# A change to a kernel

A Trainium2 kernel in raw Bass. Each change is traced through the code before it is run; then its result is given, and at the end why.

## The inputs

From the reference program:

~~~python
D_MODEL = 1024
BATCH = 1
SEQ = 128
DEPTH = 2
DEC_BATCH = 1
DEC_SEQ = 512
PAST_LEN = 128
GRID_W = 64
N_HEADS = 16
N_KV_HEADS = 4
HEAD_DIM = D_MODEL // N_HEADS
Q_W = N_HEADS * HEAD_DIM
KV_W = N_KV_HEADS * HEAD_DIM
AXIS_DIM = HEAD_DIM // 2
ROPE_THETA = 10000.0
Q_BLOCK = 128
D_CONV = D_MODEL // 2
CONV_K = 31
N_EXPERTS = 16
N_GROUPS = 4
EXPERTS_PER_GROUP = N_EXPERTS // N_GROUPS
TOP_K = 2
D_EXPERT = D_MODEL // 4
IN_W = Q_W + 2 * KV_W + 2 * D_CONV + 2 * D_MODEL
EPS = 1e-6
kernel_name = "hybrid_prefix_diffusion_gqa_conformer_moe_step"
_drawn_inputs = setup_inputs
def setup_inputs(seed: int = 0) -> dict:
    key = jax.random.key(seed)
    ks = jax.random.split(key, 32)
    f32 = jnp.float32
    def nrm(k, shape, scale):
        return jax.random.normal(k, shape, f32) * scale
    D = D_MODEL
    return {
        'x_prompt': nrm(ks[0], (BATCH, SEQ, D), 1.0),
        'x_sample': nrm(ks[1], (DEC_BATCH, DEC_SEQ, D), 1.0),
        'cache_k': nrm(ks[2], (DEC_BATCH, DEPTH, PAST_LEN, N_KV_HEADS, HEAD_DIM), 1.0),
        'cache_v': nrm(ks[3], (DEC_BATCH, DEPTH, PAST_LEN, N_KV_HEADS, HEAD_DIM), 1.0),
        'c': nrm(ks[4], (DEC_BATCH, D), 1.0),
        'c_ctx': nrm(ks[5], (D,), 1.0),
        'norm1_g': 1.0 + nrm(ks[6], (DEPTH, D), 0.02),
        'w_ada': nrm(ks[7], (DEPTH, D, 6 * D), 0.5 * D ** -0.5),
        'b_ada': nrm(ks[8], (DEPTH, 6 * D), 0.02),
        'w_in': nrm(ks[9], (DEPTH, D, IN_W), D ** -0.5),
        'q_norm_g': 1.0 + nrm(ks[10], (DEPTH, HEAD_DIM), 0.02),
        'k_norm_g': 1.0 + nrm(ks[11], (DEPTH, HEAD_DIM), 0.02),
        'w_attn_o': nrm(ks[12], (DEPTH, Q_W, D), Q_W ** -0.5),
        'conv_w': nrm(ks[13], (DEPTH, CONV_K, D_CONV), CONV_K ** -0.5),
        'conv_b': nrm(ks[14], (DEPTH, D_CONV), 0.02),
        'conv_ln_g': 1.0 + nrm(ks[15], (DEPTH, D_CONV), 0.02),
        'conv_ln_b': nrm(ks[16], (DEPTH, D_CONV), 0.02),
        'w_conv_o': nrm(ks[17], (DEPTH, D_CONV, D), D_CONV ** -0.5),
        'w_out': nrm(ks[18], (DEPTH, D, D), D ** -0.5),
        'norm2_g': 1.0 + nrm(ks[19], (DEPTH, D), 0.02),
        'w_router': nrm(ks[20], (D, N_EXPERTS), D ** -0.5),
        'router_bias': nrm(ks[21], (N_EXPERTS,), 0.01),
        'w_gate': nrm(ks[22], (DEPTH, N_EXPERTS, D, D_EXPERT), D ** -0.5),
        'w_up': nrm(ks[23], (DEPTH, N_EXPERTS, D, D_EXPERT), D ** -0.5),
        'w_down': nrm(ks[24], (DEPTH, N_EXPERTS, D_EXPERT, D), D_EXPERT ** -0.5),
        'final_norm_g': 1.0 + nrm(ks[25], (D,), 0.02),
    }
def setup_inputs(seed=0):
    import zlib
    import numpy as np
    out = dict(_drawn_inputs(seed))
    spreads = {}
    factors = {'cache_k': 3.371,
     'cache_v': 2.797,
     'q_norm_g': 3.439,
     'conv_ln_g': 3.364,
     'conv_ln_b': 6.157,
     'final_norm_g': 2.795}
    for name, (base, spread) in spreads.items():
        noise = np.random.default_rng([zlib.crc32(name.encode()), seed]).standard_normal(out[name].shape)
        drawn = base * np.exp(spread * noise) if base else spread * noise
        out[name] = __import__('jax').numpy.asarray(drawn.astype(out[name].dtype))
    for name, factor in factors.items():
        out[name] = (out[name] * factor).astype(out[name].dtype)
    return out
~~~

## The kernel

This version passes the check below. Parts that the changes do not touch are left out, as marked.

~~~python
# ... lines 1 to 3 stand in the diff
from concourse import mybir
F32, F32R = mybir.dt.float32, mybir.dt.float32r
U32, I32 = mybir.dt.uint32, mybir.dt.int32
ALU, ACT, AX = mybir.AluOpType, mybir.ActivationFunctionType, mybir.AxisListType
P = 128
D = 1024
DEPTH = 2
KC = D // P
LT, NT = 4, 5
NLAT, NTOK = LT * P, NT * P
HALF = NTOK // 2
NH, NKV, DH = 16, 4, 64
# ... lines 16 to 21 left out
UNIT = 2048
# ... lines 23 to 32 left out
N_QKV, N_GLU, N_ADA, N_GATE, N_CO, N_OUT = 6, 4, 24, 16, 4, 4
U_QKV = 0
U_GLU = U_QKV + N_QKV
U_ADA = U_GLU + N_GLU
U_GATE = U_ADA + N_ADA
U_CO = U_GATE + N_GATE
U_OUT = U_CO + N_CO
U_MOE = U_OUT + N_OUT
N_UNITS = U_MOE + 3 * (NE - 1)
GATE_UP_DOWN = [(1, 0), (1, 1)]
# ... lines 43 to 45 left out
UNIT_OF = {ek: U_MOE + i for i, ek in enumerate(GATE_UP_DOWN)}
MODW = 4 * 512
NJ = MODW // 512
MOD_ORDER = (1, 2, 0)
ADA_HEADS = N_ADA // 2
# ... lines 51 to 54 left out
        self.count = {"before": {}, "layer": {}, "after": {}}
# ... lines 56 to 60 left out
        self.count[self.section][sem] = n
# ... lines 62 to 74 left out
        before = self.known.count["before"].get(sem, 0)
        per = self.known.count["layer"].get(sem, 0)
# ... lines 77 to 87 left out
        self.led, self.sems, self.l, self.steps = ledger, sems, None, 0
    def at(self, *event, previous=False):
        if self.led.known is None:
            return self.sems("uncounted"), 1
        sem, value = self.led.value(event, self.l, previous)
        return self.sems(sem), value
    def up(self, sem, *event, by=1):
        self.led.raised(sem, event or None, by)
        return self.sems(sem), by
# ... lines 97 to 101 left out
    def filled(self, name):
        return self.up(f"psum_full{self.bank(name)}", "filled", name)
# ... lines 104 to 109 left out
def _build(nc, io, out, ledger, ctx):
    semd = {}
    def sems(name):
        if name not in semd:
            semd[name] = ctx.enter_context(nc.semaphore(name))
        return semd[name]
    base = (nc.sbuf_base + 63) // 64 * 64
    KB = 1024
    R_RAW = base
    R_W = R_RAW + 16 * KB
    R_Q = R_W + 32 * KB
    R_U = R_Q + 20 * KB
    R_A = R_U + 40 * KB
# ... lines 123 to 125 left out
    def at(name, shape, dt, offset):
        return nc.alloc_sbuf_tensor_at(name, shape, dt, offset=offset)
# ... lines 128 to 133 left out
    raw = at("raw", [P, 2, UNIT], F32, R_RAW)
    raw_x = [at(f"raw_x{i}", [P, UNIT], F32, R_A + (68 + 8 * i) * KB) for i in range(2)]
    w_hi = at("w_hi", [P, 2, UNIT], F32R, R_W)
    w_lo = at("w_lo", [P, 2, UNIT], F32R, R_W + 16 * KB)
    wx_hi = at("wx_hi", [P, 2, UNIT], F32R, R_A)
    wx_lo = at("wx_lo", [P, 2, UNIT], F32R, R_A + 16 * KB)
    rows1 = at("rows1", [P, 2, 2, D], F32, R_A + 24 * KB)
    um = at("um", [P, 2, D], F32, R_A + 40 * KB)
    h_cur = at("h_cur", [P, NT, D], F32, R_Q)
    xn = at("xn", [P, NT, D], F32, R_U)
    u_hi = at("u_hi", [P, KC, NTOK], F32R, R_U)
    u_lo = at("u_lo", [P, KC, NTOK], F32R, R_U + 20 * KB)
    q_tok = at("q_tok", [P, NT, QW], F32, R_Q)
# ... lines 147 to 153 stand in the diff
    kr = at("kr", [P, 6, KVW], F32, R_A + 41 * KB)
    vr = at("vr", [P, 6, KVW], F32, R_A + 47 * KB)
    sq = at("sq", [P, D], F32, R_A + 61 * KB)
    rot = at("rot", [P, D], F32, R_A + 65 * KB)
    glu = at("glu", [P, CCH, CW], F32, R_G)
    sgb = at("sgb", [P, 2, NTOK], F32, R_A + 53 * KB)
    o_hi = at("o_hi", [P, KC, NTOK], F32R, R_A)
    o_lo = at("o_lo", [P, KC, NTOK], F32R, R_A + 20 * KB)
    sgc = at("sgc", [P, KC, NTOK], F32, R_A + 40 * KB)
    cv = at("cv", [P, CCH, CO], F32, R_A + 60 * KB)
    sga = at("sga", [P, NTOK], F32, R_A + 60 * KB + 10752)
# ... lines 165 to 210 left out
    ident = const("ident", [P, P])
# ... lines 212 to 215 left out
    cosr = const("cosr", [P, LT, DH])
    sinr = const("sinr", [P, LT, DH])
    rq = at("rq", [P, 2, LT, DH], F32, R_A + 69 * KB)
    rk = at("rk", [P, 2, LT, DH], F32, R_A + 71 * KB)
    gq = const("gq", [P, 2, DH])
# ... lines 221 to 227 stand in the diff
    lnb = const("lnb", [P, CCH])
    ssq = const("ssq", [P, 8])
    std = const("std", [P, 8])
    rstd = const("rstd", [P, 8])
    hss = const("hss", [P, NT, NH + NKV])
    hrs = const("hrs", [P, NT, NH + NKV])
    nmax = const("nmax", [P, 2, LT])
    rsum = const("rsum", [P, 2, LT])
# ... lines 236 to 294 left out
    ps = ctx.enter_context(nc.psum_tensor("ps", [P, 8, 512], F32))
    def dram(name, shape, dt=F32):
        return nc.dram_tensor(name, shape, dt, kind="Internal").ap()
    mod_d = dram("mod_d", (2, 6 * D))
# ... lines 299 to 325 left out
    def w_of(n, hi):
        if n in (U_QKV + 2, U_QKV + 3):
            return (wx_lo, wx_hi)[hi][:, n % 2, :]
        return (w_lo, w_hi)[hi][:, n % 2, :]
# ... lines 330 to 333 left out
    def _(eng):
        T = Counts(ledger, sems)
        last = {}
        def fill(name, bank=None):
            b = fills.take(name, bank)
            if b in last:
                eng.wait_ge(*T.at("drained", last[b]))
            last[b] = name
            return b
        mm = nc.tensor.matmul
        def ada(g, k, src, ready):
            b = fill(("ada", g), 7) if k == 0 else fills.of["ada", g]
            eng.wait_ge(*ready)
            for j in range(NJ):
                ins = mm(ps[32 * j:32 * j + 32, b, :], cs[:, k, :], src[:, j * 512:(j + 1) * 512], start=(k == 0), stop=(k == KC - 1))
            if k < KC - 1:
                ins.then_inc(*T.up("ada_used", "ada_used", g, k))
            else:
# ... lines 352 to 363 stand in the diff
        with eng.Fori(0, DEPTH) as l:
            T.l = l
            def ada_of(u):
                g, k = divmod(u, KC)
                ada(MOD_ORDER[g], k, raw_of(U_ADA + u), T.at("w_raw", U_ADA + u))
            def u_transposes(t):
                eng.wait_ge(*T.at("um", t))
                for half in range(2):
                    b = fill(("uT", t, half), 2 * (t % 2) + half)
# ... lines 373 to 384 left out
            def first_columns(t):
                b = fill(("qkv", 0, t), 4 + t % 4)
                eng.wait_ge(*T.at("u_lo", t))
                for kh in range(2):
                    if t == 0:
                        eng.wait_ge(*T.at("w_lo", U_QKV + kh))
# ... lines 391 to 402 left out
            for nu in range(1, 3):
                bs = [fill(("qkv", nu, t)) for t in range(NT)]
                for kh in range(2):
                    n = U_QKV + 2 * nu + kh
                    eng.wait_ge(*T.at("w_lo", n))
# ... lines 408 to 422 left out
            for j in range(CCH):
                eng.wait_ge(*T.at("w_lo", U_GLU + j))
# ... lines 425 to 428 left out
            for g2 in range(NKV // 2):
                for part, blocks in ((0, range(4)), (1, range(4, 6))):
                    b = fill(("kT", g2, part))
                    for i, blk in enumerate(blocks):
# ... lines 433 to 444 stand in the diff
                if h >= NH:
                    return
                g = h // GQ
                if t == 0:
# ... lines 449 to 457 stand in the diff
                if h >= NH:
# ... lines 459 to 469 stand in the diff
            def values(h, k):
                g = h // GQ
                ob = fill(("O", h), 6) if k == 0 else fills.of["O", h]
                eng.wait_ge(*T.at("drained", ("PT", h, k)))
                for x in range(2):
                    ins = mm(ps[:, ob, :], v_hl[:, k, g, :], (pt_hi, pt_lo)[x][:, (h * NT + k) % 3, :],
                             start=(k == 0 and x == 0), stop=(k == NT - 1 and x == 1))
                if k == NT - 1:
                    ins.then_inc(*T.filled(("O", h)))
                else:
                    ins.then_inc(*T.up("pt_used", "pt_used", h, k))
            def ctx_transpose(h):
                eng.wait_ge(*T.at("ctx_probs", h))
                b = fill(("PTc", h), 3)
# ... lines 484 to 490 stand in the diff
                ins.then_inc(*T.filled(("Oc", h)))
            q_transposes(0)
            for t in range(LT):
# ... lines 494 to 521 stand in the diff
            ctx_values(NH - 1)
            def conv_tokens():
                eng.wait_ge(*T.at("cv"))
                for t in range(NT):
                    b = fill(("cvT", t))
                    c0 = t * P if t < LT else CTX0
                    for c in range(CCH):
                        ins = nc.tensor.transpose(ps[:, b, c * P:(c + 1) * P], cv[:, c, c0:c0 + P], ident[:, :])
                    ins.then_inc(*T.filled(("cvT", t)))
            for b8 in range(KC):
                if b8 == KC - 1:
                    conv_tokens()
                eng.wait_ge(*T.at("w_lo", gate_units(b8)[0]))
# ... lines 535 to 539 left out
                eng.wait_ge(*T.at("w_lo", gate_units(b8)[1]))
# ... lines 541 to 543 left out
            for c in range(CCH):
                for part, tiles in ((0, range(LT)), (1, (LT,))):
# ... lines 546 to 548 left out
                    ins.then_inc(*T.filled(("cT", c, part)))
            eng.wait_ge(*T.at("c_lo", CCH - 1))
            for b8 in range(KC):
# ... lines 552 to 557 left out
                if b8 == 6:
                    b = fill(("blog",))
                    eng.wait_ge(*T.at("drained", ("bw",)))
                    mm(ps[:, b, 0:2 * NE], ones[0:2, :], bwm[:, :, :].rearrange("p i e -> p (i e)"), start=True, stop=True).then_inc(*T.filled(("blog",)))
# ... lines 562 to 662 left out
            def down_of(e):
# ... lines 664 to 671 left out
                eng.wait_ge(*T.at("w_lo", UNIT_OF[e, 2]))
                down((e + 1) % 2).then_inc(*T.up("y_full", "y_full", e))
            xe_transposes(0)
            for e in range(NE):
                if e == 0:
                    eng.wait_ge(*T.at("xt_hi", 0))
                    eng.wait_ge(*T.at("e0_in", 0))
                    eng.wait_ge(*T.at("e0_in", 1))
                    gate_up_f().then_inc(*T.up("gu_full", "gu_full", e))
                else:
                    eng.wait_ge(*T.at("xt_split", e))
                    eng.wait_ge(*T.at("w_lo", UNIT_OF[e, 0]))
                    eng.wait_ge(*T.at("w_lo", UNIT_OF[e, 1]))
                    gate_up((e + 1) % 2).then_inc(*T.up("gu_full", "gu_full", e))
                xe_transposes(e + 1)
                if e:
                    down_of(e - 1)
                eng.wait_ge(*T.at("h_ready", e))
                h_transposes().then_inc(*T.up("ht_full", "ht_full", e))
# ... lines 691 to 696 left out
            o0 = eng.value_load(start_i[0:1, OVT + 1:OVT + 2], min_val=0, max_val=(DEPTH - 1) * OVT)
# ... lines 698 to 729 left out
    def size(n):
        if U_GATE <= n < U_CO and (n - U_GATE) % 2 == 1:
            return KC * P
        if U_CO <= n < U_OUT:
            return CCH * 256
        return UNIT
    A_hs = h_d.rearrange("(t p) d -> p t d", p=P)
    @block.sync
    def _(eng):
        S = Counts(ledger, sems)
# ... lines 740 to 745 left out
        with eng.Fori(0, DEPTH) as l:
# ... lines 747 to 774 left out
            for u in range(N_ADA):
                g, k = divmod(u, KC)
                of = l if MOD_ORDER[g] else DEPTH - 1 - l
                c0 = MOD_ORDER[g] * MODW
# ... lines 779 to 793 left out
            def part(k):
# ... lines 795 to 842 left out
    def _(eng):
        A = Counts(ledger, sems)
# ... lines 845 to 851 left out
        with eng.Fori(0, DEPTH) as l:
# ... lines 853 to 902 left out
            act(hrs[:, :, 0:NH], hss[:, :, 0:NH], ACT.Sqrt, bias=eps[:, :], scale=1.0 / DH).then_inc(*A.up("a_ss", "q_hstd"))
            hi(U_QKV + 6)
            hi(U_QKV + 7)
            for t in range(NT):
                eng.wait_ge(*A.at("filled", ("qkv", 2, t)))
                b = A.bank(("qkv", 2, t))
                act(kr[:, t + 1, :], ps[:, b, 0:KVW], ACT.Copy).then_inc(*A.up("a_kv", "k_raw", t))
                act(vr[:, t + 1, :], ps[:, b, KVW:2 * KVW], ACT.Copy).then_inc(*A.drained(("qkv", 2, t)))
            eng.wait_ge(*A.at("cache_loaded"))
            eng.wait_ge(*A.at("drained", ("qkv", 2, NT - 1)))
            act(v_hl[:, :, :, 0:DH], vr[:, :, :].rearrange("p b (g d) -> p b g d", g=NKV), ACT.Copy).then_inc(*A.up("a_v", "v_hi"))
            eng.wait_ge(*A.at("k_hss"))
            act(hrs[:, :, NH:NH + NKV], hss[:, :, NH:NH + NKV], ACT.Sqrt, bias=eps[:, :], scale=1.0 / DH).then_inc(*A.up("a_ss", "k_hstd"))
            for j in range(CCH):
# ... lines 917 to 920 left out
                for i in range(2):
                    eng.wait_ge(*A.at("filled", ("gb", j, i)))
                    b = A.bank(("gb", j, i))
                    act(sgb[:, j % 2, i * HALF:(i + 1) * HALF], ps[:, b, 0:HALF], ACT.Sigmoid).then_inc(*A.drained(("gb", j, i)))
            for g2 in range(NKV // 2):
                for part, (c0, n) in enumerate(((0, 512), (512, 256))):
                    eng.wait_ge(*A.at("filled", ("kT", g2, part)))
                    b = A.bank(("kT", g2, part))
                    for x in range(2):
                        for y in range(2):
                            act(k_hi[y * DH:(y + 1) * DH, 2 * g2 + x, c0:c0 + n], ps[x * DH:(x + 1) * DH, b, 0:n], ACT.Copy).then_inc(*A.up("a_k", "k_hi", g2, part, x, y))
            def q_hi(h2):
                for part, (c0, n) in enumerate(((0, NLAT), (NLAT, P))):
# ... lines 934 to 942 stand in the diff
                eng.wait_ge(*A.at("nmax", h, t))
                eng.wait_ge(*A.at("filled", ("S", h, t, 0)))
                b0 = A.bank(("S", h, t, 0))
                eng.wait_ge(*A.at("filled", ("S", h, t, 1)))
                if h >= 2 and t == 0:
                    eng.wait_ge(*A.at("filled", ("PT", h - 2, NT - 1)))
                ins = act(probs[:, h % 2, t, :].rearrange("p (a b) -> p a b", a=2), ps[:, b0:b0 + 2, 0:HALF], ACT.Exp,
                          bias=nmax[:, h % 2, t:t + 1], accum_out=rsum[:, h % 2, t:t + 1])
                ins.then_inc(*A.drained(("S", h, t, 0)))
                ALIAS(("drained", ("S", h, t, 1)), ("drained", ("S", h, t, 0)))
            def ctx_exp(h):
                if h >= NH:
                    return
                eng.wait_ge(*A.at("cmax", h))
                eng.wait_ge(*A.at("filled", ("Sc", h)))
                b = A.bank(("Sc", h))
                if h >= 2:
                    eng.wait_ge(*A.at("filled", ("PTc", h - 2)))
                act(ctxp[:, h % 2, :], ps[:, b, 0:P], ACT.Exp, bias=cmax[:, h % 2:h % 2 + 1],
                    accum_out=csum[:, h % 2:h % 2 + 1]).then_inc(*A.drained(("Sc", h)))
            def probs_hi(h, kc):
                k = h * NT + kc
                eng.wait_ge(*A.at("filled", ("PT", h, kc)))
                b = A.bank(("PT", h, kc))
                if k >= 3:
                    hh, kk = divmod(k - 3, NT)
                    eng.wait_ge(*A.at(*(("pt_used", hh, kk) if kk < NT - 1 else ("filled", ("O", hh)))))
                act(pt_hi[:, k % 3, :], ps[:, b, :], ACT.Copy).then_inc(*A.up("a_pt", "pt_hi", h, kc))
            def ctx_hi(h):
                eng.wait_ge(*A.at("filled", ("PTc", h)))
                b = A.bank(("PTc", h))
                if h >= 2:
                    eng.wait_ge(*A.at("filled", ("Oc", h - 2)))
                act(cpt_hi[:, h % 2, :], ps[:, b, 0:P], ACT.Copy).then_inc(*A.up("a_pt", "cpt_hi", h))
            def out_half(h):
                eng.wait_ge(*A.at("filled", ("O", h)))
                b = A.bank(("O", h))
                if h >= 1:
                    eng.wait_ge(*A.at("drained", ("O", h - 1)))
                act(osb[:, :], ps[DH:P, b, :], ACT.Copy).then_inc(*A.up("a_o", "o_half", h))
            def ctx_out_half(h):
                eng.wait_ge(*A.at("filled", ("Oc", h)))
                b = A.bank(("Oc", h))
                if h >= 1:
                    eng.wait_ge(*A.at("drained", ("Oc", h - 1)))
                act(oscb[:, :], ps[DH:P, b, 0:P], ACT.Copy).then_inc(*A.up("a_o", "oc_half", h))
            q_hi(0)
            eng.wait_ge(*A.at("kv_free"))
            for t in range(LT):
# ... lines 992 to 1011 stand in the diff
                    hi(U_GATE)
                    hi(U_GATE + 1)
            ctx_out_half(NH - 1)
            eng.wait_ge(*A.at("drained", ("O", NH - 1)))
            eng.wait_ge(*A.at("drained", ("Oc", NH - 1)))
            for k in range(KC):
                act(o_hi[:, k, :].rearrange("p (t n) -> p t n", t=NT), o_t[:, :, k, :], ACT.Copy).then_inc(*A.up("a_oh", "o_hi", k))
            for b8 in range(KC):
# ... lines 1020 to 1024 left out
                for i in range(2):
                    eng.wait_ge(*A.at("filled", ("gta", b8, i)))
                    b = A.bank(("gta", b8, i))
                    act(sga[:, i * HALF:(i + 1) * HALF], ps[:, b, 0:HALF], ACT.Sigmoid).then_inc(*A.drained(("gta", b8, i)))
                if b8 == 0:
                    eng.wait_ge(*A.at("o_split"))
                for i in range(2):
                    eng.wait_ge(*A.at("filled", ("gtc", b8, i)))
                    b = A.bank(("gtc", b8, i))
                    act(sgc[:, b8, i * HALF:(i + 1) * HALF], ps[:, b, 0:HALF], ACT.Sigmoid).then_inc(*A.drained(("gtc", b8, i)))
                hi(gate_units(b8)[0] + 2)
                hi(gate_units(b8)[1] + 2)
            for c in range(CCH):
                if c >= 2:
                    eng.wait_ge(*A.at("c_lo", c - 2))
                for part, (c0, n) in enumerate(((0, NLAT), (NLAT, P))):
                    eng.wait_ge(*A.at("filled", ("cT", c, part)))
                    b = A.bank(("cT", c, part))
                    act(c_f[:, c % 2, c0:c0 + n], ps[:, b, 0:n], ACT.Silu, bias=lnb[:, c:c + 1], scale=lng[:, c:c + 1]).then_inc(*A.drained(("cT", c, part)))
                eng.wait_ge(*A.at("drained", ("cT", c, 1)))
                act(c_hi[:, c, :], c_f[:, c % 2, :], ACT.Copy).then_inc(*A.up("a_c", "c_hi", c))
            for j in range(N_CO):
                hi(U_CO + j + 2)
                for b8 in (2 * j, 2 * j + 1):
                    eng.wait_ge(*A.at("merged", b8))
                    act(m_hi[:, b8, :], m_t[:, b8, :], ACT.Copy).then_inc(*A.up("a_m", "m_hi", b8))
# ... lines 1051 to 1133 left out
            for t in range(NT):
                if t >= 3:
                    eng.wait_ge(*A.at("h", t - 3))
                eng.dma_start(y_in[:, t % 3, :, :], y_d.rearrange("(x t p) d -> t p x d", p=P, x=2)[t]).then_inc(*A.up(f"y_in{t}", "y_in", t, by=16))
    @block.vector
    def _(eng):
        V = Counts(ledger, sems)
# ... lines 1141 to 1143 left out
        eng.sem_inc(*V.up("v_lo"))
        eng.wait_ge(*V.at("x_in"))
        eng.sem_inc(*V.up("v_h", by=NT))
        def modulation(g):
# ... lines 1148 to 1150 left out
            if g == 0:
                eng.wait_ge(*V.at("mod_out", 1))
            v.tensor_tensor(mrow[:, mod_slot(g), :], ps[:, b, :], adab[:, mod_slot(g), :], ALU.add).then_inc(*V.drained(("ada", g)))
        def scale_row(g):
# ... lines 1155 to 1157 left out
            v.scalar_tensor_tensor(out=rows, in0=rows, scalar=1.0, in1=n1row[64:P, :], op0=ALU.add, op1=ALU.mult).then_inc(*V.up("v_arow", "arow", g))
        eng.wait_ge(*V.at("filled", ("n1T",)))
        b = V.bank(("n1T",))
        v.tensor_copy(n1t[:, :], ps[0:DEPTH * KC, b, 0:P]).then_inc(*V.drained(("n1T",)))
# ... lines 1162 to 1164 left out
        with eng.Fori(0, DEPTH) as l:
            V.l = l
            def lo(n):
                eng.wait_ge(*V.at("w_hi", n))
                if n < U_MOE:
                    if n == U_QKV:
                        eng.wait_ge(*V.at("arow", "first"))
# ... lines 1172 to 1178 stand in the diff
            def um_of(t):
                eng.wait_ge(*V.at("std1", t))
                v.reciprocal(rstd[:, t:t + 1], std[:, t:t + 1]).then_inc(*V.step())
                eng.wait_ge(*V.at("v", V.steps))
# ... lines 1183 to 1188 left out
                v.scalar_tensor_tensor(out=um[:, t % 2, :], in0=h_cur[:, t, :], scalar=rstd[:, t:t + 1], in1=rows1[:, t // LT, 1, :],
                                       op0=ALU.mult, op1=ALU.mult).then_inc(*V.step())
                eng.wait_ge(*V.at("v", V.steps))
                v.tensor_tensor(um[:, t % 2, :], um[:, t % 2, :], rows1[:, t // LT, 0, :], ALU.add).then_inc(*V.up("v_um", "um", t))
            def u_lo_of(t):
# ... lines 1194 to 1196 left out
                v.tensor_tensor(u_lo[:, :, t * P:(t + 1) * P], ps[:, b:b + 2, :].rearrange("p a (c n) -> p (a c) n", n=P),
                                u_hi[:, :, t * P:(t + 1) * P].bitcast(F32), ALU.subtract).then_inc(*V.drained(("uT", t, 0)))
# ... lines 1199 to 1273 left out
            v.tensor_tensor(v_hl[:, :, :, DH:2 * DH], vr[:, :, :].rearrange("p b (g d) -> p b g d", g=NKV),
                            v_hl[:, :, :, 0:DH].bitcast(F32), ALU.subtract).then_inc(*V.up("v_v", "v_lo_half"))
            eng.wait_ge(*V.at("k_hstd"))
            v.reciprocal(hrs[:, :, NH:NH + NKV], hrs[:, :, NH:NH + NKV]).then_inc(*V.step())
            eng.wait_ge(*V.at("v", V.steps))
            for t in range(NT):
                eng.wait_ge(*V.at(*(("k_done", t - 1) if t else ("q_done", LT))))
# ... lines 1281 to 1283 left out
            v.memset(glu[:, :, PAD + NLAT:PAD + NLAT + 2 * PAD], 0.0).then_inc(*V.step())
            v.memset(glu[:, :, CW - PAD:CW], 0.0).then_inc(*V.step())
            k_pad = V.steps
            for j in range(CCH):
                for i in range(2):
# ... lines 1289 to 1291 left out
                    if i == 0:
                        v.tensor_tensor(glu[:, j, PAD:PAD + HALF], ps[:, b, 0:HALF], sgb[:, j % 2, 0:HALF], ALU.mult).then_inc(*V.drained(("ga", j, i)))
                    else:
                        n = NLAT - HALF
                        v.tensor_tensor(glu[:, j, PAD + HALF:PAD + NLAT], ps[:, b, 0:n], sgb[:, j % 2, HALF:NLAT], ALU.mult).then_inc(*V.step())
                        v.tensor_tensor(glu[:, j, PAD + CTX0:PAD + CTX0 + P], ps[:, b, n:HALF], sgb[:, j % 2, NLAT:NTOK], ALU.mult).then_inc(*V.drained(("ga", j, i)))
                ALIAS(("glu", j), ("drained", ("ga", j, 1)))
            for g2 in range(NKV // 2):
                for part, (c0, n) in enumerate(((0, 512), (512, 256))):
                    eng.wait_ge(*V.at("filled", ("kT", g2, part)))
                    b = V.bank(("kT", g2, part))
                    for x in range(2):
                        for y in range(2):
                            eng.wait_ge(*V.at("k_hi", g2, part, 1, 1))
                            ins = v.tensor_tensor(k_lo[y * DH:(y + 1) * DH, 2 * g2 + x, c0:c0 + n], ps[x * DH:(x + 1) * DH, b, 0:n],
                                                  k_hi[y * DH:(y + 1) * DH, 2 * g2 + x, c0:c0 + n].bitcast(F32), ALU.subtract)
                            if x == 1 and y == 1:
                                ins.then_inc(*V.drained(("kT", g2, part)))
                            else:
                                ins.then_inc(*V.step())
            def q_lo(h2):
                for part, (c0, n) in enumerate(((0, NLAT), (NLAT, P))):
                    eng.wait_ge(*V.at("filled", ("qT", h2, part)))
# ... lines 1315 to 1322 stand in the diff
                            ins.then_inc(*V.step())
                for x in range(2):
                    ALIAS(("q_st", 2 * h2 + x), ("drained", ("qT", h2, 1)))
            def maxima(h, t):
                if h >= NH:
                    return
                eng.wait_ge(*V.at("filled", ("S", h, t, 0)))
                b0 = V.bank(("S", h, t, 0))
                eng.wait_ge(*V.at("filled", ("S", h, t, 1)))
                v.tensor_reduce(nmax[:, h % 2, t:t + 1], ps[:, b0:b0 + 2, 0:HALF], axis=AX.XY, op=ALU.max, negate=True).then_inc(*V.up("v_max", "nmax", h, t))
            def ctx_maximum(h):
                if h >= NH:
                    return
                eng.wait_ge(*V.at("filled", ("Sc", h)))
                b = V.bank(("Sc", h))
                v.tensor_reduce(cmax[:, h % 2:h % 2 + 1], ps[:, b, 0:P], axis=AX.X, op=ALU.max, negate=True).then_inc(*V.up("v_max", "cmax", h))
            def normalise(h, tiles):
                if h >= NH:
                    return
                t0, t1 = tiles[0], tiles[-1] + 1
                eng.wait_ge(*V.at("drained", ("S", h, t1 - 1, 0)))
                v.reciprocal(rsum[:, h % 2, t0:t1], rsum[:, h % 2, t0:t1]).then_inc(*V.step())
                eng.wait_ge(*V.at("v", V.steps))
                for t in tiles:
                    ins = v.tensor_scalar(probs[:, h % 2, t, :], probs[:, h % 2, t, :], rsum[:, h % 2, t:t + 1], None, ALU.mult)
                    ins.then_inc(*V.up("v_p", *(("probs", h) if t == LT - 1 else ())))
            def ctx_normalise(h):
                if h >= NH:
                    return
                eng.wait_ge(*V.at("drained", ("Sc", h)))
                v.reciprocal(csum[:, h % 2:h % 2 + 1], csum[:, h % 2:h % 2 + 1]).then_inc(*V.step())
                eng.wait_ge(*V.at("v", V.steps))
                v.tensor_scalar(ctxp[:, h % 2, :], ctxp[:, h % 2, :], csum[:, h % 2:h % 2 + 1], None, ALU.mult).then_inc(*V.up("v_p", "ctx_probs", h))
            def probs_lo(h, kc):
                eng.wait_ge(*V.at("pt_hi", h, kc))
                eng.wait_ge(*V.at("filled", ("PT", h, kc)))
                b = V.bank(("PT", h, kc))
                k = (h * NT + kc) % 3
                v.tensor_tensor(pt_lo[:, k, :], ps[:, b, :], pt_hi[:, k, :].bitcast(F32), ALU.subtract).then_inc(*V.drained(("PT", h, kc)))
            def ctx_lo(h):
# ... lines 1363 to 1365 left out
                v.tensor_tensor(cpt_lo[:, h % 2, :], ps[:, b, 0:P], cpt_hi[:, h % 2, :].bitcast(F32), ALU.subtract).then_inc(*V.drained(("PTc", h)))
            def ctx_output(h):
                x = h % 2
                eng.wait_ge(*V.at("oc_half", h))
                eng.wait_ge(*V.at("filled", ("Oc", h)))
                b = V.bank(("Oc", h))
                v.tensor_tensor(o_t[x * DH:(x + 1) * DH, LT, h // 2, :], ps[0:DH, b, 0:P], oscb[:, :], ALU.add).then_inc(*V.drained(("Oc", h)))
            def output(h):
# ... lines 1374 to 1377 left out
                v.tensor_tensor(o_t[x * DH:(x + 1) * DH, 0:LT, h // 2, :],
                                ps[0:DH, b, :].rearrange("p (t n) -> p t n", t=LT), osb[:, :].rearrange("p (t n) -> p t n", t=LT), ALU.add).then_inc(*V.drained(("O", h)))
            q_lo(0)
            for t in range(LT):
                maxima(0, t)
            ctx_maximum(0)
# ... lines 1384 to 1412 stand in the diff
                v.tensor_tensor(o_lo[:, k, :].rearrange("p (t n) -> p t n", t=NT), o_t[:, :, k, :],
                                      o_hi[:, k, :].rearrange("p (t n) -> p t n", t=NT).bitcast(F32), ALU.subtract).then_inc(*V.up("v_oh", *(("o_split",) if k == KC - 1 else ())))
            eng.wait_ge(*V.at("o_split"))
# ... lines 1416 to 1420 left out
            def conv_norm():
# ... lines 1422 to 1433 left out
                for t in range(NT):
                    eng.wait_ge(*V.at("filled", ("cvT", t)))
                    b = V.bank(("cvT", t))
                    v.tensor_scalar(cn[:, t, :], ps[:, b, :], bag[:, t, 0:1], rstd[:, t:t + 1], ALU.subtract, ALU.mult).then_inc(*V.drained(("cvT", t)))
# ... lines 1438 to 1741 left out
            for t in range(NT):
                y = y_in[:, t % 3, :, :]
                eng.wait_ge(*V.at("y_in", t))
                v.tensor_tensor(y[:, 0, :], y[:, 0, :], y[:, 1, :], ALU.add).then_inc(*V.step())
                eng.wait_ge(*V.at("v", V.steps))
# ... lines 1747 to 1752 stand in the diff
        for t in range(NT):
            eng.wait_ge(*V.at("fin_std", t))
            v.reciprocal(rstd[:, t:t + 1], std[:, t:t + 1]).then_inc(*V.step())
# ... lines 1756 to 1759 left out
    def _(eng):
        A = Counts(ledger, sems)
        ledger.section = "after"
        for t in range(NT):
# ... lines 1764 to 1768 left out
            nc.scalar.activation(std[:, t:t + 1], ssq[:, t:t + 1], ACT.Sqrt, bias=eps[:, :], scale=1.0 / D).then_inc(*A.up("a_fin", "fin_std", t))
    @block.gpsimd
    def _(eng):
        G = Counts(ledger, sems)
        g_ = nc.gpsimd
        ledger.section = "before"
        def dma(dst, src, sem, *event):
            eng.dma_start(dst, src).then_inc(*G.up(sem, *event, by=16))
        eng.sem_inc(*G.up("g_lo", by=2))
# ... lines 1778 to 1785 left out
        g_.memset(n1row[:, :], 0.0).then_inc(*G.up("g_c"))
        g_.memset(ident[:, :], 0.0).then_inc(*G.up("g_c", "id0"))
# ... lines 1788 to 1790 left out
        eng.sem_inc(sems("passed_G"), 1)
        g_.affine_select(out=tri[:, :], in_=tri[:, :], compare_op=ALU.is_ge, fill=0.0, base=-1, pattern=[[1, P]], channel_multiplier=-1).then_inc(*G.up("g_c", "tri"))
# ... lines 1793 to 1796 left out
        g_.memset(adab[:, :, :], 0.0).then_inc(*G.up("g_c", "ident"))
        eng.wait_ge(*G.at("ident"))
        eng.sem_inc(sems("passed_G"), 1)
# ... lines 1800 to 1803 left out
        def modulation(g):
            eng.wait_ge(*G.at(*(("drained", ("ada", g)) if g in (1, 2) else ("arow", g))))
            eng.sem_inc(sems("passed_G"), 1)
            for i in range(2):
                c0 = 0 if g == "first" else g * MODW
# ... lines 1809 to 1818 left out
        eng.wait_ge(*G.at("drained", ("n1T",)))
        eng.sem_inc(sems("passed_G"), 1)
        dma(n1_d, n1t[:, :], "g_n1d", "n1_out")
        eng.wait_ge(*G.at("n1_out"))
        eng.sem_inc(sems("passed_G"), 1)
# ... lines 1824 to 1828 left out
        eng.wait_ge(*G.at("mod_out", "first"))
        eng.sem_inc(sems("passed_G"), 1)
        modulated_rows()
        ledger.section = "layer"
        with eng.Fori(0, DEPTH) as l:
# ... lines 1834 to 1844 stand in the diff
                k = size(n)
                g_.tensor_tensor(w_lo[:, n % 2, 0:k], raw[:, n % 2, 0:k], w_hi[:, n % 2, 0:k].bitcast(F32), ALU.subtract).then_inc(*G.up("g_lo", "w_lo", n))
            for x, name in enumerate(("q_norm_g", "k_norm_g")):
                dma(gq[:, x, :], io[name][bass.ds(l, 1), :].broadcast_to([P, DH]), "g_small")
# ... lines 1849 to 1854 left out
            eng.sem_inc(sems("passed_G"), 1)
# ... lines 1856 to 1860 left out
            eng.sem_inc(sems("passed_G"), 1)
            eng.wait_ge(*G.at(*used(U_ADA - 1)))
            eng.sem_inc(sems("passed_G"), 1)
            g_.memset(n1row[:, :], 0.0).then_inc(*G.up("g_c"))
            g_.memset(adab[:, :, :], 0.0).then_inc(*G.up("g_c", "adab_zero"))
            eng.wait_ge(*G.at("adab_zero"))
            eng.sem_inc(sems("passed_G"), 1)
# ... lines 1868 to 1870 left out
            eng.wait_ge(*G.at("k_done", LT))
            eng.sem_inc(sems("passed_G"), 1)
# ... lines 1873 to 1875 left out
            eng.sem_inc(sems("passed_G"), 1)
            g_.memset(ssq[:, 6:7], 0.0).then_inc(*G.up("g_c", "kv_free"))
            modulation(1)
# ... lines 1879 to 1886 stand in the diff
            eng.sem_inc(sems("passed_G"), 1)
            for i in range(2):
                dma(c2col[:, i, :, :].rearrange("p s (h c) -> p (s h) c", h=2),
                    mod_d[i, SH2:SH2 + 2 * D].rearrange("(r p c) -> p r c", p=P, c=4), "c2_ld", "c2_in", i)
            for n in range(U_GATE + 2, U_MOE):
                lo(n)
            eng.wait_ge(*G.at("tab"))
            eng.sem_inc(sems("passed_G"), 1)
            eng.wait_ge(*G.at("xe_zero"))
            eng.sem_inc(sems("passed_G"), 1)
            eng.wait_ge(*G.at("u2_out"))
            eng.sem_inc(sems("passed_G"), 1)
            def wait_apart(sem, value):
                eng.wait_ge(sems(sem), value)
                eng.sem_inc(sems("passed_G"), 1)
# ... lines 1902 to 1909 left out
            def gather_of(e):
                if e >= 2:
                    eng.wait_ge(*G.at("xt_full", e - 2))
                    eng.sem_inc(sems("passed_G"), 1)
                gather(e % 2, tab_u[:, 0, e:e + 1]).then_inc(*G.up(f"xe_landed{e % 2}", "xe_landed", e, by=16))
            def scatter_of(e):
                eng.wait_ge(*G.at("y_drained", e))
                eng.sem_inc(sems("passed_G"), 1)
                scatter(e % 2, tab_u[:, 1, e:e + 1]).then_inc(*G.up(f"y_sent{e % 2}", "y_sent", e, by=16))
# ... lines 1919 to 1928 left out
            eng.sem_inc(sems("passed_G"), 1)
# ... lines 1930 to 1932 left out
            eng.sem_inc(sems("passed_G"), 1)
            eng.wait_ge(*G.at("starts"))
            eng.sem_inc(sems("passed_G"), 1)
# ... lines 1936 to 1949 left out
                eng.sem_inc(sems("passed_G"), 1)
                dma(h_d[t * P:(t + 1) * P, :], h_cur[:, t, :], "h_st", "h_stored", t)
        ledger.section = "after"
        G.l = None
# ... lines 1954 to 1956 left out
            eng.sem_inc(sems("passed_G"), 1)
# ... lines 1958 to 1962 left out
        eng.sem_inc(sems("passed_G"), 1)
        eng.wait_ge(*G.at("y_out", NT - 1))
        eng.sem_inc(sems("passed_G"), 1)
        eng.wait_ge(*G.at("kv_out"))
        eng.sem_inc(sems("passed_G"), 1)
# ... lines 1968 to 2008 left out
~~~

## The check

Each version is built for the chip and then run in the instruction-level simulator with its race detector on. The run must end, and the outputs must be finite and agree with the reference within bounds. A version can fail by a data race, a semaphore race, a deadlock, NaN or inf, wrong values, a read of memory that it has not written, or a refusal by the build. The simulator fills memory that was never written with NaN and refuses most reads of bytes that still belong to an earlier tile.

## Change 1, to the kernel above

~~~diff
--- before.py
+++ after.py
@@ -1,3 +1,4 @@
+import itertools
 from contextlib import ExitStack
 import numpy as np
 import concourse.bass as bass
@@ -147,7 +148,7 @@
     k_hi = at("k_hi", [P, NKV, 6 * P], F32R, R_A)
     k_lo = at("k_lo", [P, NKV, 6 * P], F32R, R_A + 12 * KB)
     v_hl = at("v_hl", [P, 6, NKV, 2 * DH], F32R, R_A + 24 * KB)
-    q_st = at("q_st", [P, 2, NTOK], F32R, R_A + 36 * KB)
+    q_sts = [at("q_st0", [P, 2, NTOK], F32R, R_A + 36 * KB), at("q_st1", [P, 2, NTOK], F32R, R_W + 12 * KB)]
     probs = at("probs", [P, 2, LT, NTOK], F32, R_A + 41 * KB)
     pt_hi = at("pt_hi", [P, 3, NLAT], F32R, R_A + 61 * KB)
     pt_lo = at("pt_lo", [P, 3, NLAT], F32R, R_A + 67 * KB)
@@ -221,7 +222,7 @@
     gp = const("gp", [P, 2, DH])
     n1col = const("n1col", [P, DEPTH, KC])
     n1t = at("n1t", [DEPTH * KC, P], F32, R_A)
-    n1row = at("n1row", [P, 512], F32, R_W + 16 * KB)
+    n1row = at("n1row", [P, 512], F32, R_W + 20 * KB)
     convw = const("convw", [P, CCH, TAPS])
     convb = const("convb", [P, CCH])
     lng = const("lng", [P, CCH])
@@ -352,12 +353,13 @@
                 ins.then_inc(*T.filled(("ada", g)))
         ledger.section = "before"
         eng.wait_ge(*T.at("ident"))
-        eng.wait_ge(*T.at("n1_in"))
-        b = fill(("n1T",))
-        mm(ps[0:DEPTH * KC, b, 0:P], n1col[:, :, :].rearrange("p l k -> p (l k)"), ident[:, :], start=True, stop=True).then_inc(*T.filled(("n1T",)))
         eng.wait_ge(*T.at("cs"))
         for k in range(KC):
             ada("first", k, raw_slot(k % 4), T.at("w_first", k))
+            if k == 3:
+                eng.wait_ge(*T.at("n1_in"))
+                b = fill(("n1T",))
+                mm(ps[0:DEPTH * KC, b, 0:P], n1col[:, :, :].rearrange("p l k -> p (l k)"), ident[:, :], start=True, stop=True).then_inc(*T.filled(("n1T",)))
         for name, by in (("ov_yfull", 1), ("ov_gu", 1), ("ov_xt", 1)):
             eng.sem_inc(sems(name), by)
         ledger.section = "layer"
@@ -433,12 +435,13 @@
                         ins = nc.tensor.transpose(ps[:, b, i * P:(i + 1) * P], kr[:, blk, g2 * P:(g2 + 1) * P], ident[:, :])
                     ins.then_inc(*T.filled(("kT", g2, part)))
             eng.wait_ge(*T.at("q_ready"))
+            turn = itertools.count()
             def q_transposes(h2):
-                b = fill(("qT", h2, 0), 2)
+                b = fill(("qT", h2, 0), 4 + next(turn) % 2)
                 for t in range(LT):
                     ins = nc.tensor.transpose(ps[:, b, t * P:(t + 1) * P], q_tok[:, t, h2 * P:(h2 + 1) * P], ident[:, :])
                 ins.then_inc(*T.filled(("qT", h2, 0)))
-                b = fill(("qT", h2, 1), 3)
+                b = fill(("qT", h2, 1), 4 + next(turn) % 2)
                 ins = nc.tensor.transpose(ps[:, b, 0:P], q_tok[:, LT, h2 * P:(h2 + 1) * P], ident[:, :])
                 ins.then_inc(*T.filled(("qT", h2, 1)))
             def scores(h, t):
@@ -449,9 +452,9 @@
                     eng.wait_ge(*T.at("q_st", h))
                 for i in range(2):
                     b = fill(("S", h, t, i), 2 * ((t + 1) % 2) + i)
-                    mm(ps[:, b, 0:HALF], q_st[:, h % 2, t * P:(t + 1) * P], k_hi[:, g, i * HALF:(i + 1) * HALF],
+                    mm(ps[:, b, 0:HALF], q_sts[h // 2 % 2][:, h % 2, t * P:(t + 1) * P], k_hi[:, g, i * HALF:(i + 1) * HALF],
                        start=True, stop=False)
-                    ins = mm(ps[:, b, 0:HALF], q_st[:, h % 2, t * P:(t + 1) * P], k_lo[:, g, i * HALF:(i + 1) * HALF],
+                    ins = mm(ps[:, b, 0:HALF], q_sts[h // 2 % 2][:, h % 2, t * P:(t + 1) * P], k_lo[:, g, i * HALF:(i + 1) * HALF],
                              start=False, stop=True)
                     ins.then_inc(*T.filled(("S", h, t, i)))
             def ctx_scores(h):
@@ -459,11 +462,11 @@
                     return
                 g = h // GQ
                 b = fill(("Sc", h), 2)
-                mm(ps[:, b, 0:P], q_st[:, h % 2, NLAT:NTOK], k_hi[:, g, NTOK:NTOK + P], start=True, stop=False)
-                ins = mm(ps[:, b, 0:P], q_st[:, h % 2, NLAT:NTOK], k_lo[:, g, NTOK:NTOK + P], start=False, stop=True)
+                mm(ps[:, b, 0:P], q_sts[h // 2 % 2][:, h % 2, NLAT:NTOK], k_hi[:, g, NTOK:NTOK + P], start=True, stop=False)
+                ins = mm(ps[:, b, 0:P], q_sts[h // 2 % 2][:, h % 2, NLAT:NTOK], k_lo[:, g, NTOK:NTOK + P], start=False, stop=True)
                 ins.then_inc(*T.filled(("Sc", h)))
             def p_transposes(h, kc):
-                b = fill(("PT", h, kc), 4 + (h * NT + kc) % 2)
+                b = fill(("PT", h, kc), 4 + next(turn) % 2)
                 for t in range(LT):
                     ins = nc.tensor.transpose(ps[:, b, t * P:(t + 1) * P], probs[:, h % 2, t, kc * P:(kc + 1) * P], ident[:, :])
                 ins.then_inc(*T.filled(("PT", h, kc)))
@@ -484,7 +487,7 @@
                 ins = nc.tensor.transpose(ps[:, b, 0:P], ctxp[:, h % 2, :], ident[:, :])
                 ins.then_inc(*T.filled(("PTc", h)))
             def ctx_values(h):
-                b = fill(("Oc", h), 0)
+                b = fill(("Oc", h), 3)
                 eng.wait_ge(*T.at("drained", ("PTc", h)))
                 for x in range(2):
                     ins = mm(ps[:, b, 0:P], v_hl[:, 5, h // GQ, :], (cpt_hi, cpt_lo)[x][:, h % 2, :], start=(x == 0), stop=(x == 1))
@@ -494,28 +497,28 @@
                 scores(0, t)
             ctx_scores(0)
             for h in range(NH):
-                if h + 1 < NH and (h + 1) % 2 == 0:
-                    q_transposes((h + 1) // 2)
+                scores(h + 1, 0)
+                scores(h + 1, 1)
                 eng.wait_ge(*T.at("probs", h))
                 p_transposes(h, 0)
                 p_transposes(h, 1)
+                scores(h + 1, 2)
+                values(h, 0)
+                p_transposes(h, 2)
+                if h < ADA_HEADS:
+                    ada_of(2 * h)
+                scores(h + 1, 3)
+                values(h, 1)
+                p_transposes(h, 3)
                 if h:
                     ctx_values(h - 1)
-                if h < ADA_HEADS:
-                    ada_of(2 * h)
-                scores(h + 1, 0)
-                p_transposes(h, 2)
-                values(h, 0)
-                scores(h + 1, 1)
-                p_transposes(h, 3)
-                values(h, 1)
-                scores(h + 1, 2)
+                if h % 2 == 0 and h + 2 < NH:
+                    q_transposes(h // 2 + 1)
                 if h < ADA_HEADS:
                     ada_of(2 * h + 1)
+                ctx_scores(h + 1)
+                values(h, 2)
                 p_transposes(h, 4)
-                values(h, 2)
-                scores(h + 1, 3)
-                ctx_scores(h + 1)
                 ctx_transpose(h)
                 values(h, 3)
                 values(h, 4)
@@ -934,9 +937,9 @@
                     eng.wait_ge(*A.at("filled", ("qT", h2, part)))
                     b = A.bank(("qT", h2, part))
                     for x in range(2):
-                        if h2 >= 1 and part == 0:
-                            eng.wait_ge(*A.at("filled", ("Sc", 2 * h2 - 2 + x)))
-                        act(q_st[0:DH, x, c0:c0 + n], ps[x * DH:(x + 1) * DH, b, 0:n], ACT.Copy, scale=DH ** -0.5).then_inc(*A.up("a_q", "q_hi", h2, part, x))
+                        if h2 >= 2 and part == 0:
+                            eng.wait_ge(*A.at("filled", ("Sc", 2 * h2 - 4 + x)))
+                        act(q_sts[h2 % 2][0:DH, x, c0:c0 + n], ps[x * DH:(x + 1) * DH, b, 0:n], ACT.Copy, scale=DH ** -0.5).then_inc(*A.up("a_q", "q_hi", h2, part, x))
             def exps(h, t):
                 if h >= NH:
                     return
@@ -992,20 +995,20 @@
                 exps(0, t)
             ctx_exp(0)
             for h in range(NH):
-                if h + 1 < NH and (h + 1) % 2 == 0:
-                    q_hi((h + 1) // 2)
+                exps(h + 1, 0)
                 probs_hi(h, 0)
+                exps(h + 1, 1)
                 probs_hi(h, 1)
+                exps(h + 1, 2)
+                probs_hi(h, 2)
+                exps(h + 1, 3)
+                probs_hi(h, 3)
                 if h:
                     ctx_out_half(h - 1)
-                probs_hi(h, 2)
-                exps(h + 1, 0)
-                probs_hi(h, 3)
-                exps(h + 1, 1)
+                if h % 2 == 0 and h + 2 < NH:
+                    q_hi(h // 2 + 1)
+                ctx_exp(h + 1)
                 probs_hi(h, 4)
-                exps(h + 1, 2)
-                exps(h + 1, 3)
-                ctx_exp(h + 1)
                 ctx_hi(h)
                 out_half(h)
                 if h == NH - 3:
@@ -1172,7 +1175,13 @@
                         eng.wait_ge(*V.at("h", NT - 1, previous=True))
                     if n == U_QKV + 1:
                         eng.wait_ge(*V.at("mod_out", "first"))
-                    v.tensor_tensor(w_of(n, 0), raw[:, n % 2, :], w_of(n, 1).bitcast(F32), ALU.subtract).then_inc(*V.up("v_lo", "w_lo", n))
+                    if n == U_GATE:
+                        eng.wait_ge(*V.at("arow", 0))
+                    if n == U_GATE + 1:
+                        eng.wait_ge(*V.at("mod_out", 2))
+                        eng.wait_ge(*V.at("mod_out", 0))
+                    k = size(n)
+                    v.tensor_tensor(w_of(n, 0)[:, 0:k], raw[:, n % 2, 0:k], w_of(n, 1)[:, 0:k].bitcast(F32), ALU.subtract).then_inc(*V.up("v_lo", "w_lo", n))
                     return
                 ins = v.tensor_tensor(expert_half(n, 0), expert_raw(n), expert_half(n, 1).bitcast(F32), ALU.subtract)
                 ins.then_inc(*V.up("v_lo", "w_lo", n))
@@ -1315,8 +1324,8 @@
                     b = V.bank(("qT", h2, part))
                     eng.wait_ge(*V.at("q_hi", h2, part, 1))
                     for x in range(2):
-                        ins = v.scalar_tensor_tensor(out=q_st[DH:P, x, c0:c0 + n], in0=ps[x * DH:(x + 1) * DH, b, 0:n], scalar=DH ** -0.5,
-                                                     in1=q_st[0:DH, x, c0:c0 + n].bitcast(F32), op0=ALU.mult, op1=ALU.subtract)
+                        ins = v.scalar_tensor_tensor(out=q_sts[h2 % 2][DH:P, x, c0:c0 + n], in0=ps[x * DH:(x + 1) * DH, b, 0:n], scalar=DH ** -0.5,
+                                                     in1=q_sts[h2 % 2][0:DH, x, c0:c0 + n].bitcast(F32), op0=ALU.mult, op1=ALU.subtract)
                         if x == 1:
                             ins.then_inc(*V.drained(("qT", h2, part)))
                         else:
@@ -1384,29 +1393,31 @@
             normalise(0, range(LT))
             ctx_normalise(0)
             for h in range(NH):
-                if h + 1 < NH and (h + 1) % 2 == 0:
-                    q_lo((h + 1) // 2)
+                maxima(h + 1, 0)
+                maxima(h + 1, 1)
                 probs_lo(h, 0)
                 probs_lo(h, 1)
                 if h in (4, 8, 12):
                     modulation(MOD_ORDER[h // 4 - 1])
                 if h == 12:
                     scale_row(0)
+                maxima(h + 1, 2)
+                normalise(h + 1, range(0, 2))
+                probs_lo(h, 2)
+                maxima(h + 1, 3)
+                probs_lo(h, 3)
                 if h:
                     ctx_output(h - 1)
-                maxima(h + 1, 0)
-                probs_lo(h, 2)
-                maxima(h + 1, 1)
-                probs_lo(h, 3)
-                maxima(h + 1, 2)
+                if h % 2 == 0 and h + 2 < NH:
+                    q_lo(h // 2 + 1)
+                normalise(h + 1, range(2, LT))
+                ctx_maximum(h + 1)
                 probs_lo(h, 4)
-                maxima(h + 1, 3)
-                ctx_maximum(h + 1)
-                normalise(h + 1, range(0, 2))
-                normalise(h + 1, range(2, LT))
                 ctx_normalise(h + 1)
                 ctx_lo(h)
                 output(h)
+            lo(U_GATE)
+            lo(U_GATE + 1)
             ctx_output(NH - 1)
             for k in range(KC):
                 eng.wait_ge(*V.at("o_hi", k))
@@ -1747,6 +1758,8 @@
                 v.tensor_tensor(y[:, 0, :], y[:, 0, :], g2_row[:, t // LT, :], ALU.mult).then_inc(*V.step())
                 eng.wait_ge(*V.at("v", V.steps))
                 v.tensor_tensor(h_cur[:, t, :], ha_in[:, t, :], y[:, 0, :], ALU.add).then_inc(*V.up("v_h", "h", t))
+            eng.sem_inc(*V.up("psum_drained3", by=7))
+            eng.sem_inc(*V.up("v_p", by=7))
         V.l = None
         ledger.section = "after"
         eng.wait_ge(*V.at("fin_in"))
@@ -1834,11 +1847,6 @@
             G.l = l
             def lo(n):
                 eng.wait_ge(*G.at("w_hi", n))
-                if n == U_GATE + 1:
-                    eng.wait_ge(*G.at("mod_out", 2))
-                    eng.sem_inc(sems("passed_G"), 1)
-                    eng.wait_ge(*G.at("mod_out", 0))
-                    eng.sem_inc(sems("passed_G"), 1)
                 if n >= U_MOE:
                     g_.tensor_tensor(expert_half(n, 0), expert_raw(n), expert_half(n, 1).bitcast(F32), ALU.subtract).then_inc(*G.up("g_lo", "w_lo", n))
                     return
@@ -1879,8 +1887,6 @@
             bias(0, DEPTH - 1 - l)
             modulation(2)
             modulation(0)
-            for n in range(U_GATE, U_GATE + 2):
-                lo(n)
             eng.wait_ge(*G.at("drained", ("O", NH - 1)))
             eng.sem_inc(sems("passed_G"), 1)
             eng.wait_ge(*G.at("mod_out", 1))
~~~

### Trace

1. The hunks, in order.
- `import itertools`.
- `q_st` (5 KiB) becomes `q_sts`: `q_st0` in the old place, `q_st1` at R_W + 12 KB.
- `n1row` (2 KiB) moves from R_W + 16 KB to R_W + 20 KB.
- The `n1T` matmul moves after `ada("first", 3, ...)`.
- `q_transposes` and `p_transposes` share banks 4 and 5 through `turn`.
- `scores`, `ctx_scores`, `q_hi`, `q_lo` index `q_sts` by pair parity.
- `Oc` goes from bank 0 to bank 3.
- The head loops of tensor, scalar and vector are reordered.
- `lo(U_GATE)` and `lo(U_GATE + 1)` move from GpSimd to vector with their waits; vector `lo` takes `size(n)`.
- Vector raises `psum_drained3` and `v_p` by 7 at layer end.

2. Bytes of `q_st1`. It holds 2 × 640 × 4 = 5120 B, so R_W + 12..17 KB. `w_hi` slots are 0..8 and 8..16 KB; `w_lo` slots are 16..24 and 24..32 KB. So `q_st1` covers the upper half of `w_hi` slot 1 and 1 KB of `w_lo` slot 0. Earlier owners are units 9 (U_GLU + 3) and 8. Can the first write come too early? `q_hi(1)` waits `("filled", ("qT", 1, 0))`, and that transpose follows every GLU matmul on the tensor queue; the Trainium skill's tensor page says matmuls complete in program order. GpSimd's lo subtraction that reads unit 9's hi half was waited on by those matmuls. This closes.

3. Later owners of the same bytes. U_GATE = 34 is slot 0, U_GATE + 1 slot 1 with `size` KC*P = 1024, 4 KB. Its hi half at that size is R_W + 8..12 KB, below `q_st1`. Scalar issues `hi(U_GATE + 1)` at h = 13 while heads 14 and 15 still need `q_st1`; a full-width write would race. The body of `hi` is left out; the deleted GpSimd path and the new vector path read only 0:k. U_GATE's lo half, 16..24 KB, does overlap `q_st1`, but vector writes it after `output(15)`, which depends on `filled O 15`; the tensor queue places every head-15 score before that. Closed for the printed writers.

4. `n1row` at 20..22 KB. Does it still precede U_GATE's lo half? `scale_row(0)` runs at h = 12 and raises `arow 0`; `lo(U_GATE)` waits `V.at("arow", 0)`. U_GATE + 1 waits `mod_out` 2 and 0, the two waits deleted from GpSimd. At the layer's start, `lo(U_QKV)` waits `arow first`. In the layer the GpSimd memset follows `used(U_ADA - 1)`, after the GLU units. The new place and `q_st1` are disjoint. The places of `adab` and `mrow` are left out, so overlap with them cannot be summed.

5. `n1T` in the prelude. Could its wait form a cycle? Tensor does k = 0..3, then `n1_in`, `n1T`, then k = 4..7. Vector waits for `n1T` before its modulation, and that needs k = 7; the order is consistent. Bank 7 is open for `ada("first")`; the body of `fills.take` that chooses the free bank is left out. A bank other than 7 leaves the accumulation untouched.

6. Banks in the head loop at h = 0. `scores(1, 0)` takes banks 2 and 3: bank 2 waits `Sc(0)`, drained by `ctx_exp(0)` before the loop. `scores(1, 1)` takes 0 and 1 after `exps(0, 3)`. Transposes PT0, PT1, PT2, PT3, qT0, qT1, PT4 take 4, 5 alternately, continued from the two turns of `q_transposes(0)`. Total turns are 16 + 80 = 96. PT4 needs qT0's drain by `q_lo`; scalar runs `q_hi` and vector `q_lo` before their PT4 steps. No cycle.

7. Middle trip, h = 6. Vector does maxima(7, 0), (7, 1); scalar exps(7, 0), probs_hi(6, 0), exps(7, 1), probs_hi(6, 1), exps(7, 2). Vector's maxima(7, 2) follows probs_lo(6, 1), whose hi half scalar has issued before exps(7, 2). Tensor's scores(7, 2) needs only exps(7, 0); scores(7, 3) needs exps(7, 1). `probs_hi(6, 3)` needs `pt_used(6, 0)`, and `values(6, 0)` needs only `probs_lo(6, 0)`. `probs_hi(6, 4)` needs `values(6, 1)`, issued earlier. `ctx_exp(7)` needs `ctx_maximum(7)`, which follows `q_lo(4)` and `normalise(7, 2..3)`, both fed by earlier scalar work. Every wait points back to issued work.

8. Bank 3 in that trip: S(7, 0, 1), S(7, 2, 1), Oc(5), PTc(6). Does Oc(5) overwrite unread scores? `fill` waits `drained S(7, 2, 1)`, aliased to exps(7, 2), and that exp waited for maxima(7, 2). PTc(6) waits for vector's `ctx_output(5)`, placed before vector's later waits. Scalar's `ctx_out_half(5)` precedes the vector read through `oc_half`, so the two engines do not meet in the bank. PSUM collision is excluded.

9. Reuse of `q_sts`. At h = 6, `q_hi(4)` writes buffer 0 and waits `Sc(4)` and `Sc(5)`. Each Sc follows its four scores, so every reader of pair 2 has finished. Vector's half waits `q_hi(..., 1)`, which follows both waits. Pair 4 is first read at `scores(8, 0)` in trip 7, behind `q_st 8`. Readers use `h // 2 % 2`, writers `h2 % 2`: equal. Closed.

10. `normalise(h + 1, range(0, 2))` waits only for bank 0's drain of t = 1. Is t = 0 covered? Vector has just run maxima(h + 1, 2), whose bank-2 scores waited for t = 0's drain. For t = 2 and 3 the wait is on exps(h + 1, 3), and vector has already waited `pt_hi(h, 2)`, issued after exps(h + 1, 2) on the scalar FIFO. `probs` halves alternate, and exps at t = 0 waits for PT(h - 1, 4).

11. Last trip. At h = 15 the head-16 calls return, for vector and scalar by `if h >= NH: return`. `ctx_values(15)` takes bank 3 after PTc(15) drains. Vector's `lo(U_GATE)` waits scalar's h = 13 work, and `mod_out` 2 and 0 need only ada drains and `arow 0` from h ≤ 12. GpSimd's wait for `drained O 15` comes later. No cycle. Modulation at h = 4, 8, 12 follows ada units 7, 15, 23 issued at h = 3, 7, 11.

12. The two `sem_inc` lines. The PSUM page warns that a sequencer increment can fire before earlier engine work ends. Vector has waited `y_in` for all tiles, far behind every bank-3 drain and `v_p` step; only an `h` write may be in flight, on another semaphore. The next layer's tensor work waits for `um` from later vector instructions. The ledger counts the 7 through `up`. Two `passed_G` increments per layer go away; no printed line waits on that semaphore.

13. Operands: the vector subtraction takes two SBUF inputs, both from partition 0; `q_lo` has one PSUM and one SBUF input. Both are legal.

14. Weighing: no printed line yields a fault. The riskiest access is `q_st1` over the weight halves, closed by the qT fill order at the start and by `output(15)` before `lo(U_GATE)` at the end. Remaining doubt lies in `hi`, `fills.take` and the offsets of `adab` and `mrow`. The forecast is a pass.

Verdict before the run: it passes the check (chance of passing: 77 in 100).

### Result

The version failed with a data race.

~~~text
RaceCondition: Single-core race (core 0)
READ(mod_d) without proper synchronization with prior op WRITE(mod_d) that updates mod_st2 to 16, but this READ only waited on mod_st2 >= 0. Both are SDMA packets (numbered per (queue, engine) ring, over the whole run, in the order their producers registered them): prior is packets on SWDGE queue 0 (qPoolDynamic) engines 8,9,10,11 (#43 on engine 0); current is packets on SWDGE queue 0 (qPoolDynamic) engines 0,1,2,3,4,5,6,7,8,9,10,11,12,13,14,15 (#47 on engine 0): the two DMAs spray these bytes over their engines differently (or the simulator does not know which engine moves which byte of one o [cut]
Prior Instruction I-14439 :  PL DMACopy out=[dt.float32@mod_d_set+4096:[[512, 4], [1, 512]]] in=[dt.float32@mrow_155_set+512:[[32768, 4], [1, 512]]] queue=qPoolDynamic mode=Copy oob_is_err=True cce_op=AluOpType.bypass single_packet=False ant_dge_precooked=False  update:S[mod_st2]+=16
Current Instruction I-14453 :  PL DMACopy out=[dt.float32@c2col_160_set:[[32, 128], [4, 4], [1, 4]]] in=[dt.float32@mod_d_set+3072:[[4, 128], [512, 4], [1, 4]]] queue=qPoolDynamic mode=Copy oob_is_err=True cce_op=AluOpType.bypass single_packet=False ant_dge_precooked=False  update:S[c2_ld]+=16
~~~

## Trying a fix

The message, cut in the middle, says that the Pool DMA filling `c2col` read `mod_d` without waiting on `mod_st2`. The prior DMA writes four runs of 512 elements from 4096, 4096..6143, which is `MODW` * 2, the store of `modulation(2)`. The current DMA reads four runs from 3072, 3072..5119. It thus needs groups 1 and 2, but GpSimd now waits only for `("mod_out", 1)`. Before the change, `lo(U_GATE + 1)` on GpSimd waited for `mod_out` 2 and 0 ahead of this read. The hunk deleting those waits set off the fault; vector's copies do not order Pool's read, and one queue does not order a read after an earlier write. A repair can supply Pool's own wait. Placing both after `modulation(0)` also restores group 0's ordering for later Pool work, likely including left-out reads.

~~~diff
--- before.py
+++ after.py
@@ -1888,4 +1888,8 @@
             modulation(2)
             modulation(0)
+            eng.wait_ge(*G.at("mod_out", 2))
+            eng.sem_inc(sems("passed_G"), 1)
+            eng.wait_ge(*G.at("mod_out", 0))
+            eng.sem_inc(sems("passed_G"), 1)
             eng.wait_ge(*G.at("drained", ("O", NH - 1)))
             eng.sem_inc(sems("passed_G"), 1)
~~~

GpSimd reaches the `c2col` read only after the full counts of all three stores, so the bytes 3072..5119 have landed. Both waits follow the DMAs that raise them, and those need only ada drains and `arow 0` from h = 12, so no cycle arises. `passed_G` regains its two increments per layer. Vector keeps its waits and the moved subtractions. The remaining risk is a second race hidden by this one, in `hi` or another left-out line that relied on GpSimd's old `w_hi` waits. Chance of passing: 80 in 100.

The patched version passed the check.

The run confirms that Pool's own waits close the race, and no second fault showed; the patched version was not run on a chip. The wait for `mod_out` 2 is the cure. The wait for `mod_out` 0 is more order than this load needs, since group 0 ends at 2047; its use for later Pool work was a guess at left-out lines. The change stays whole.

## Why change 1 failed

The deciding rule is on the Trainium skill's DMA page: a DMA's read is not ordered after an earlier DMA's write, even in one ring, so the reader is to be issued after the full count of the first DMA's semaphore, which its issuer's own wait or a chain of waits can show. By that page a chip may read stale bytes too. Several heads of work separate store and load, so a hit is unlikely (not run).

The trace in hindsight. Step 4 went wrong. It saw "`mod_out` 2 and 0, the two waits deleted from GpSimd", found them again on vector, and weighed them only for on-chip bytes (`n1row`, `adab`, `mrow`). It did not ask what else a wait protects on the engine that loses it. Step 12 then counted the lost `passed_G` increments but not the lost order.

The value of `SH2` is left out, but the printed slice `mod_d[i, SH2:SH2 + 2 * D]` is 2048 long. With `mod_out` 1 as the one modulation wait printed between the deleted loop and that load, the slice would have to be exactly group 1, which no step asked. Step 11 used GpSimd's wait for `drained` of head 15 only to exclude a cycle, without asking what GpSimd reads next.

Step 14's "no printed line yields a fault" is therefore false. Step 7's "`values(6, 0)` needs only `probs_lo(6, 0)`" is too narrow: its `fill(("O", h), 6)` also waits for the drain of head 5's bank by `output(5)`. That wait points back to trip 5, so the step's conclusion stands. Step 3's "heads 14 and 15 still need `q_st1`" is half false. Scalar issues `hi(U_GATE + 1)` at the end of trip 13, after `exps(14, 0)` to `exps(14, 3)` and `ctx_exp(14)`, and these have waited for every score matmul of head 14. Only head 15 still needs `q_st1` then, which is enough for the step's warning about a full-width write.

To carry over. When work moves to another engine and takes its semaphore waits along, list every later DMA and instruction that the old engine issues. Where one shares bytes with work that those waits had put ahead of it, and either of the two writes them, check that something still orders them: a wait of the old engine's own, a chain of waits, an explicit drain that covers that work, or an order that the hardware gives.
